# A change to a kernel

A Trainium2 kernel in raw Bass. Each change is traced through the code before it is run; then its result is given, and at the end why.

## The inputs

From the reference program:

~~~python
D_MODEL = 1024
BATCH = 1
SEQ = 512
DEPTH = 2
GRID_W = 64
CTX_LEN = 256
N_MOD = 9
D_FF = 2816
RMS_EPS = 1e-6
A_HEADS = 8
A_KV_HEADS = 2
A_HEAD_DIM = 64
WINDOW = 128
BLOCK = WINDOW
ROPE_BASE = 10000.0
B_HEADS = 4
B_DK = 64
B_DV = 128
B_GATE_RANK = 16
B_GATE_NORM = 16.0
B_CHUNK = 64
POOL_WINDOWS = (2, 4, 8, 16)
POOL_GROUP = D_MODEL // len(POOL_WINDOWS)
A_Q = A_HEADS * A_HEAD_DIM
A_KV = A_KV_HEADS * A_HEAD_DIM
B_QK = B_HEADS * B_DK
B_V = B_HEADS * B_DV
PROJ_SIZES = (A_Q, A_KV, A_KV, B_QK, B_QK, B_V, B_V, 2 * B_GATE_RANK)
PROJ_DIM = A_Q + 2 * A_KV + 2 * B_QK + 2 * B_V + 2 * B_GATE_RANK
MIX_OUT = A_Q + B_V
DEPTH_2 = 1
M_HEADS = 4
M_V_DIM = 128
M_QK_DIM = 64
M_CHUNK = 64
WINDOWS = (128, 512, 2048)
DILATIONS = (1, 4, 16)
ROT_DIM = A_HEAD_DIM // 4
ROPE_THETA = 500000.0
MIX_WIDTH = M_HEADS * M_V_DIM + A_HEADS * A_HEAD_DIM
IN_COLS = sum(IN_SPLITS)
HALF_STEP = 0.5
EPS = 1e-6
NEG_INF = -1e30
_drawn_inputs = setup_inputs
def setup_inputs(seed=0):
    out = dict(first_inputs(seed))
    for name, value in second_inputs(seed + 1).items():
        if name != "x":
            out[name + "_2"] = value
    return out
def setup_inputs(seed=0):
    import zlib
    import numpy as np
    out = dict(_drawn_inputs(seed))
    spreads = {}
    factors = {'b_mod': 3.782,
     'w_a2_f': 4.567,
     'b_a_f': 8.0,
     'w_a2_b': 3.524,
     'b_a_b': 8.0,
     'sink': 8.0,
     'gla_g': 7.691,
     'b_ada_2': 2.859,
     'g_ffn1_2': 8.0,
     'g_mix_2': 8.0,
     'g_q_2': 8.0,
     'g_k_2': 8.0,
     'g_mh_2': 64.0,
     'g_ffn2_2': 23.354,
     'g_final_2': 8.437}
    for name, (base, spread) in spreads.items():
        noise = np.random.default_rng([zlib.crc32(name.encode()), seed]).standard_normal(out[name].shape)
        drawn = base * np.exp(spread * noise) if base else spread * noise
        out[name] = jnp.asarray(drawn.astype(out[name].dtype))
    for name, factor in factors.items():
        out[name] = (out[name] * factor).astype(out[name].dtype)
    return out
~~~

## The kernel

This version passes the check below. Parts that the changes do not touch are left out, as marked.

~~~python
from collections import namedtuple
from contextlib import ExitStack
import numpy as np
import concourse.bass as bass
from concourse import mybir
F32 = mybir.dt.float32
F32R = mybir.dt.float32r
BF16 = mybir.dt.bfloat16
I32 = mybir.dt.int32
ALU = mybir.AluOpType
ACT = mybir.ActivationFunctionType
AXX = mybir.AxisListType.X
D = 1024
T = 512
# ... lines 15 to 20 left out
EPS = 1e-6
VS = 132
# ... lines 23 to 34 left out
MQ, MK, MV, MO, MG, DQ, DK, DV = 0, 2, 4, 8, 12, 13, 17, 21
NIN2 = 25
Tok = namedtuple("Tok", "sem value")
NONE = Tok(None, 0)
class Sig:
    def __init__(self, sem):
        self.sem, self.n = sem, 0
    def next(self, by=1):
        self.n += by
        return Tok(self.sem, self.n)
class Eng:
    def __init__(self, e):
        self.e, self.passed = e, {}
    def wait_ge(self, sem, value):
        if value > self.passed.get(id(sem), 0):
            self.e.wait_ge(sem, value)
            self.passed[id(sem)] = value
# ... lines 52 to 66 left out
        self.src, self.slot = src, P.slots[n % len(P.slots)]
        self.view = P.RAW[:, self.slot, :]
        self.landed = P.raw[self.slot].next(16)
        self.before, P.inslot[self.slot] = P.inslot[self.slot], self
        self.users = []
class Lent:
    def __init__(self, users):
        self.users = users
class LoadStep(Step):
    def __init__(self, ld):
        self.ld = ld
# ... lines 78 to 84 left out
    def __init__(self, P, name, view, src):
        self.view, self.src = view, src
        self.landed = P.s[name].next(16)
# ... lines 88 to 91 left out
        at = ring.places[ring.n % len(ring.places)]
        ring.n += 1
        self.ld = ld
        self.hi, self.lo = ring.WH[:, at, :], ring.WL[:, at, :]
        self.before, ring.at[at] = ring.at.get(at), self
# ... lines 97 to 100 left out
    def __init__(self, WH, WL, places):
        self.WH, self.WL, self.places, self.n, self.at = WH, WL, list(places), 0, {}
    def shrink(self, n):
        size = len(self.places)
        order = [self.places[(self.n - 2 + i) % size] for i in range(size)]
        self.places, self.n = order[:n], 2
        return order[n:], [self.at[at].used for at in order[n:]]
class Split(Step):
    def __init__(self, P, src, ring, loaded=None):
        self.load = None if loaded else LoadStep(Load(P, src))
        self.u = Unit(P, loaded or self.load.ld, ring)
# ... lines 112 to 124 left out
def dense(pe, out, u, ws, x, wide, first, last, done=NONE):
# ... lines 126 to 137 left out
        self.P = P
        for _ in range(3):
            self.landed = P.s["const"].next(16)
        P.consts = self.landed
        self.silu = [P.s["cond"].next() for _ in range(3)]
        P.cond = self.silu[-1]
    def sync(self, sp):
        P = self.P
# ... lines 146 to 159 left out
    def __init__(self, P, cond, dst):
        self.P, self.cond, self.dst = P, cond, dst
        self.done = P.s["sp_diag"].next()
    def vector(self, dve):
        P = self.P
# ... lines 165 to 169 left out
    def __init__(self, P, diag, half, bank, after=()):
        self.P, self.diag, self.bank, self.after = P, diag, bank, after
        self.dst = diag.dst[:, half * 512:(half + 1) * 512]
        self.summed, self.done = P.s["sp_mm"].next(), P.s["sp_out"].next()
    def tensor(self, pe):
        P = self.P
# ... lines 176 to 178 left out
        pe.e.matmul(P.banks[self.bank], P.ONE, self.dst, start=True, stop=True).then_inc(self.summed.sem, 1)
# ... lines 180 to 183 left out
    def __init__(self, P, blk, row):
        self.P, self.blk, self.row = P, blk, row
        self.conds = [P.CC, P.CX] if blk == 0 and row < 5 else [P.CC]
        self.src = [P.a["w_modt"][blk, row * 8 + f] for f in range(8)]
        self.ld, self.dots = {}, []
class ModLoad(LoadStep):
    def __init__(self, r, f):
        r.ld[f] = Load(r.P, r.src[f])
        super().__init__(r.ld[f])
class ModDot(Step):
    def __init__(self, P, row, f, view, landed, conds):
        self.P, self.row, self.f, self.view, self.landed, self.conds = P, row, f, view, landed, conds
        self.free = P.dotfree[row % 2]
        self.before = P.dotted
        self.spread = [P.spread, P.spread_x]
        self.dump = P.DUMP[:, :]
        self.done = [P.s["mod_dot"].next() for _ in conds]
        P.dotted = self.done[-1]
# ... lines 202 to 212 left out
    def __init__(self, P, k, view, landed, nf):
        self.P, self.k, self.view, self.landed, self.nf = P, k, view, landed, nf
        self.done = P.s["mod_mm"].next()
    def tensor(self, pe):
        P, k = self.P, self.k
# ... lines 218 to 223 left out
class ModDone(Step):
    def __init__(self, P, blk, row, nc, done, nf=0, mul=NONE):
        self.P, self.blk, self.row, self.done, self.nf, self.mul = P, blk, row, done, nf, mul
# ... lines 227 to 229 left out
        for _ in range(nc):
# ... lines 231 to 235 left out
        P.modt[self.i, self.jj] = self.ders[-1] or self.sums[-1]
    def vector(self, dve):
        P, jj, third, blk, row = self.P, self.jj, self.third, self.blk, self.row
        bias = P.vec("b_mod" if blk < 2 else "b_ada_2", (blk if blk < 2 else 0) * 72 + 8 * row, 8)
# ... lines 240 to 242 left out
        for j in range(len(self.sums)):
            nf = self.nf
            M, R = P.MOD[:, self.i, j, 8 * jj:8 * jj + 8], P.DER[:, self.i, :, 8 * j:8 * j + 8]
# ... lines 246 to 259 left out
    def __init__(self, P):
        self.P, self.before = P, P.rooted
        P.rooted = self.done = P.s["root"].next()
    def scalar(self, act):
        P = self.P
# ... lines 265 to 267 left out
    def __init__(self, P, w, full=False):
        self.P, self.w, self.full = P, w, full
        self.sq, self.add, self.free, self.ready = {}, {}, {}, {}
    def plan(self, k, ready):
        P = self.P
        self.free[k] = P.safree if k == 0 else P.sqfree[k % 2]
        self.ready[k] = ready
# ... lines 275 to 284 left out
        P, w = self.P, self.w
# ... lines 286 to 299 left out
        self.P, self.k, self.landed = P, k, landed
        self.free = before[k - 3] if k > 2 else NONE
        self.sq = P.s["sum_sq"].next()
        self.tile = (P.SA[:, :], P.SQ[:, 0, :], P.SQ[:, 1, :])[k % 3]
        before[k] = self.done = P.s["x_sum"].next()
# ... lines 305 to 323 left out
    def __init__(self, P, summed):
        self.P, self.newton = P, Newton(P, summed)
        P.factor = self.newton.done
    def scalar(self, act):
        P = self.P
        self.newton.scalar(act, P.R6[:, 0:128], P.banks[6][0:6, 256:384], 1024, P.EPSC[0:6, :])
    def vector(self, dve):
        P = self.P
        self.newton.vector(dve, P.R6[:, 0:128], P.R6[:, 128:256], P.banks[6][0:6, 256:384], 1024)
class Newton:
    def __init__(self, P, ss_ready):
        self.ready = ss_ready
        self.root = P.s["rs_act"].next()
        self.prod, self.half, self.done = (P.s["rs_dve"].next() for _ in range(3))
    def scalar(self, act, R, ss, width, eps):
        act.wait_ge(*self.ready)
        act.e.activation(R, ss, ACT.Abs_reciprocal_sqrt, scale=1.0 / width, bias=eps).then_inc(self.root.sem, 1)
# ... lines 341 to 348 left out
    def __init__(self, P, n, after=NONE, bank=3):
        self.P, self.n, self.after, self.bank = P, n, after, bank
    def tensor(self, pe):
        P = self.P
        pe.wait_ge(*self.after)
        for _ in range(self.n):
# ... lines 355 to 357 left out
        self.P, self.nq = P, nq
# ... lines 359 to 363 left out
        P.factor = self.newton.done
    def tensor(self, pe):
        P = self.P
        out = P.banks[7][0:6, 256:384]
        for i, (tile, ready) in enumerate(self.sat):
# ... lines 369 to 374 left out
        P = self.P
        self.newton.scalar(act, P.R6[:, 0:128], P.banks[7][0:6, 256:384], 1024, P.EPSC[0:6, :])
    def vector(self, dve):
        P = self.P
        self.newton.vector(dve, P.R6[:, 0:128], P.R6[:, 128:256], P.banks[7][0:6, 256:384], 1024)
class RstdSpread(Step):
    def __init__(self, P, nq):
        self.P, self.nq, self.ready, self.free = P, nq, P.factor, P.downfree
        P.rstd = self.done = P.s["rs_row"].next()
    def tensor(self, pe):
        P = self.P
# ... lines 386 to 392 left out
    def __init__(self, HH, HL, HC):
        self.HH, self.HL, self.HC = HH, HL, HC
        self.hi, self.lo = {}, {}
# ... lines 396 to 401 left out
    def __init__(self, P, mi, segs, h, after, ks=range(8), R=None):
        self.P, self.mi, self.segs, self.h, self.after = P, mi, segs, h, after
        self.R = [R] if R is not None else [P.banks[4], P.banks[5]]
        self.rstd = P.rstd
        self.order = [(n, k) for n in range(len(segs)) for k in ks]
        self.free, self.scaled = {}, {}
        for at in self.order:
# ... lines 409 to 413 left out
        P.downfree = self.scaled[self.order[-1]]
# ... lines 415 to 427 left out
        P, h = self.P, self.h
# ... lines 429 to 448 left out
        self.P, self.gname, self.sums, self.rstd = P, gname, sums, P.rstd
        self.done = []
# ... lines 451 to 456 left out
        P.downfree = self.done[-1]
# ... lines 458 to 462 left out
        P = self.P
# ... lines 464 to 477 left out
    def __init__(self, sums):
        self.sums = sums
# ... lines 480 to 482 left out
    def __init__(self, P, mi, k, ready):
        self.P, self.mi, self.k, self.ready = P, mi, k, ready
        self.hi, self.lo = P.ahead.hi[k, 0], P.ahead.lo[k, 0] = P.s["a_hi"].next(), P.s["a_lo"].next()
        self.gain = P.modt[mi, 1]
    def scalar(self, act):
        P, k = self.P, self.k
# ... lines 489 to 492 left out
    def __init__(self, of):
        self.of = of
    def vector(self, dve):
        of = self.of
        P, k = of.P, of.k
# ... lines 498 to 502 left out
        self.P, self.R, self.total = P, R, P.total
        self.summed = P.safree = P.s["rs_sum"].next()
        self.newton = Newton(P, self.summed)
        P.rstd = P.sqfree[0] = self.done = self.newton.done
        self.bankfree = P.biased
    def sum(self, pe):
        P = self.P
# ... lines 510 to 513 left out
        P = self.P
        self.newton.scalar(act, self.R, P.banks[7], 1024, P.EPSC)
    def vector(self, dve):
        P = self.P
# ... lines 518 to 520 left out
        self.P, self.mi, self.lds = P, mi, lds
        self.before, self.shift = P.biased, P.modt[mi, 0]
        self.part = [P.s["bias_dve"].next() for _ in range(8)]
# ... lines 524 to 526 left out
        at = [ld.slot for ld in lds]
        lo, step = min(at), abs(at[0] - at[1])
        self.view = P.RAW[:, lo:lo + step + 1:step, :]
        self.order = [at.index(lo), 1 - at.index(lo)]
    def vector(self, dve):
        P = self.P
# ... lines 533 to 544 left out
    def __init__(self, dot, bank=7):
        self.dot, self.bank = dot, bank
# ... lines 547 to 554 left out
    def __init__(self, dot, bank=7):
        self.dot, self.bank = dot, bank
        dot.P.biased = self.done = dot.P.s["bias_act"].next()
# ... lines 558 to 715 left out
    def __init__(self, up):
        self.up = up
# ... lines 718 to 759 left out
    def __init__(self, down, d):
        self.down, self.d = down, d
# ... lines 762 to 801 left out
    def sidebank(self):
        self.ns += 1
        b = self.side[self.ns % len(self.side)]
        return b, self.sidefree[b]
# ... lines 806 to 912 left out
    def __init__(self, P, x, hi, lo, ready, after=()):
        self.x, self.hi, self.lo, self.ready, self.after = x, hi, lo, ready, after
        self.hi_done, self.done = P.s["x_hi"].next(), P.s["x_lo"].next()
# ... lines 916 to 923 left out
    def __init__(self, P, name, pairs, after=()):
        self.pairs, self.after = pairs, after
        for _ in pairs:
            self.landed = P.s[name].next(16)
# ... lines 928 to 933 left out
    def __init__(self, P, dst, src, landed):
        self.dst, self.src, self.landed = dst, src, landed
        self.done = P.s["table"].next()
# ... lines 937 to 940 left out
    def __init__(self, MIX, MH, ML):
        views = lambda t: t if isinstance(t, list) else [t[:, k, :] for k in range(8)]
        self.MIX, self.MH, self.ML = MIX, views(MH), views(ML)
        self.hi, self.lo, self.order = {}, {}, []
class MixSplit(Step):
    def __init__(self, P, mix, ks, ready):
        self.mix, self.ks, self.ready = mix, ks, ready
        for k in ks:
            mix.hi[k], mix.lo[k] = P.s["m_hi"].next(), P.s["m_lo"].next()
            mix.order.append(k)
# ... lines 951 to 991 left out
    def __init__(self, P, h, g, WH, WL, split, zfree):
        self.P, self.h, self.g, self.WH, self.WL, self.split = P, h, g, WH, WL, split
        self.free = zfree.get(g - 2, NONE)
        self.out = P.wide[g % 2]
        self.done = P.s["group"].next()
# ... lines 997 to 1010 left out
    def __init__(self, P, prod, Z, zfree, ztile):
        self.prod, self.dst, self.used = prod, Z[:, prod.g % 2, :], ztile.get(prod.g - 2, NONE)
        self.done = zfree[prod.g] = P.s["pool_act"].next()
# ... lines 1014 to 1036 left out
    def __init__(self, P, mi, grp, o, bfree, sums):
        self.P, self.mi, self.grp, self.o, self.sums = P, mi, grp, o, sums
        self.k, self.b = 2 * grp.g + o, grp.bank[o]
        self.evac = bfree[self.b] = P.s["out_add"].next()
        sums.plan(self.k, self.evac)
# ... lines 1042 to 1310 left out
    def __init__(self, g, after):
        self.g, self.after = g, after
        self.t = [g.P.s["gla_z"].next() for _ in range(4)]
        g.masks, g.zeros = self.t[1], self.t[3]
# ... lines 1315 to 1362 left out
    def __init__(self, g, d):
        self.g, self.d, self.gate = g, d, g.gate[d]
        self.ln, self.done = g.P.s["gla_act"].next(), g.P.s["gla_dve"].next()
        g.logs[d] = self
# ... lines 1367 to 1377 left out
    def __init__(self, g, d, p):
        self.g, self.d, self.p, self.ready = g, d, p, g.logs[d].done
        self.done = g.P.s["gla_dve"].next()
        g.scan[d, p] = self
# ... lines 1382 to 1403 left out
    def __init__(self, g, d):
        self.g, self.d, self.q = g, d, g.exps[d]
        self.done = self.q.tq = g.P.s["gla_dve"].next()
# ... lines 1407 to 1411 left out
    def __init__(self, g, d):
        self.g, self.d, self.q = g, d, g.exps[d]
        self.exp = self.q.kexp = g.P.s["gla_act"].next()
# ... lines 1415 to 1419 left out
    def __init__(self, g, d):
        self.g, self.d, self.q = g, d, g.exps[d]
        self.done = self.q.tk = g.P.s["gla_dve"].next()
# ... lines 1423 to 1427 left out
    def __init__(self, g, d):
        self.g, self.d = g, d
        self.done = g.P.s["gla_act"].next()
        g.dec = self.done
# ... lines 1432 to 1453 left out
    def __init__(self, g, d):
        self.g, self.d, self.ready = g, d, g.ended[d]
        self.done = g.endexp[d] = g.P.s["gla_act"].next()
# ... lines 1457 to 1461 left out
    def __init__(self, g, d):
        self.g, self.d, self.ready = g, d, g.endexp[d]
        self.done = g.kedone[d] = g.P.s["gla_dve"].next()
# ... lines 1465 to 1531 left out
class GlaAtt(Step):
# ... lines 1533 to 1541 left out
    def tensor(self, pe):
# ... lines 1543 to 1547 left out
        for across in range(2):
            for d in range(2):
                for p in range(2):
                    for par in range(2):
# ... lines 1552 to 1555 left out
                        m = pe.e.matmul(P.banks[7][q, o:o + 64], g.KT[r, d, p, cl], g.QT[r, d, p, cl], start=True, stop=True,
                                        skip_group_check=True)
# ... lines 1558 to 1572 left out
class GlaOut(Step):
# ... lines 1574 to 1607 left out
    def scalar(self, act):
        g, B = self.g, self.B
        act.wait_ge(*self.done)
        act.e.activation(g.OG[:, B, :], g.P.banks[7], ACT.Copy).then_inc(self.kept.sem, 1)
        act.wait_ge(*self.kept)
        act.wait_ge(*self.efree)
        act.e.activation(g.E[:, B % 2, :], g.OG[:, B, :], ACT.Square).then_inc(self.sq.sem, 1)
    def vector(self, dve):
        g, B = self.g, self.B
        dve.wait_ge(*self.sq)
        dve.e.tensor_reduce(g.SS[:, 4 * B:4 * B + 4], g.E[:, B % 2, :].rearrange("p (h f) -> p h f", h=4), AXX,
                            ALU.add).then_inc(self.sum.sem, 1)
class GlaNewton(Step):
    def __init__(self, g):
        self.g = g
        self.newton = Newton(g.P, g.outs[3].sum)
        g.factor = self.newton.done
# ... lines 1625 to 1629 left out
    def __init__(self, g, B):
        self.g, self.B = g, B
        self.done = g.P.s["gla_dve"].next()
# ... lines 1633 to 1638 left out
class GlaNorm(Step):
# ... lines 1640 to 1645 left out
    def tensor(self, pe):
        g, P = self.g, self.g.P
        pe.wait_ge(*self.scaled)
# ... lines 1649 to 1658 left out
class NormedRope(Step):
    def __init__(self, pr, part, st, tiles):
        self.P, self.part, self.st, self.tiles = pr.P, part, st, tiles
        s = pr.P.s
        if part == 0:
            self.free = tiles.sqfree
# ... lines 1665 to 1678 stand in the diff
            st["turn"] = s["side_mm"].next()
            st["sin"] = pr.sidefree[self.b] = s["rope"].next()
            st["cos"] = s["rope"].next()
            st["done"] = tiles.tmpfree = s["rope"].next()
    def tensor(self, pe):
        P, st, ti = self.P, self.st, self.tiles
        if self.part == 1:
# ... lines 1686 to 1692 stand in the diff
            pe.e.matmul(P.banks[self.b], ti.PR[:, 0:128], st["x"], start=True, stop=True).then_inc(st["turn"].sem, 1)
    def scalar(self, act):
        P, st, ti = self.P, self.st, self.tiles
        if self.part == 0:
            act.wait_ge(*st["ready"])
# ... lines 1698 to 1722 stand in the diff
            dve.wait_ge(*self.tmpfree)
            dve.e.tensor_tensor(ti.TM, P.banks[self.b], ti.RT[:, 1, :], ALU.mult).then_inc(st["sin"].sem, 1)
            dve.e.tensor_tensor(x, x, ti.RT[:, 0, :], ALU.mult).then_inc(st["cos"].sem, 1)
            dve.wait_ge(*st["cos"])
            dve.e.tensor_tensor(x, x, ti.TM, ALU.add).then_inc(st["done"].sem, 1)
# ... lines 1728 to 1734 stand in the diff
class QGain(Step):
    def __init__(self, P, GQ8, after):
        self.P, self.GQ8, self.after = P, GQ8, after
        self.done = P.s["rope"].next()
    def vector(self, dve):
        for t in self.after:
# ... lines 1741 to 1748 stand in the diff
        self.MGL = P.at("MGL", [36, T], F32R, g + 2048)
        self.SELF = self.EM.rearrange("p (h n) -> p h n", n=128)
# ... lines 1751 to 1758 stand in the diff
        self.mdfree = {d: NONE for d in range(2)}
# ... lines 1760 to 1774 stand in the diff
        return 4 if h % 2 == 0 else 5
    def place(self, h, d, q):
        if d == 0:
# ... lines 1778 to 1782 left out
class MlTables(Step):
# ... lines 1784 to 1792 left out
    def gpsimd(self, pool):
# ... lines 1794 to 1798 left out
        pool.e.memset(m.V[:, :, :].rearrange("p j (h f) -> p (j h) f", f=VS)[:, :, 128:129], 1.0).then_inc(m.vone.sem, 1)
# ... lines 1800 to 1808 left out
class MlGates(Step):
    def __init__(self, m, ready):
        self.m, self.ready = m, ready
        self.t = [m.P.s["ml_act"].next() for _ in range(3)]
        m.gates = self.t[2]
    def scalar(self, act):
# ... lines 1815 to 1819 left out
        act.e.activation(m.EM, m.EM, ACT.Exp, scale=-1.0).then_inc(t[1].sem, 1)
        act.wait_ge(*t[1])
        act.e.activation(m.EM, m.EM, ACT.Ln, bias=1.0).then_inc(t[2].sem, 1)
# ... lines 1823 to 1826 left out
    def __init__(self, m):
        self.m = m
        self.t = [m.P.s["ml_dve"].next() for _ in range(4)]
        m.u = self.t[3]
# ... lines 1831 to 1842 left out
    def __init__(self, m):
        self.m = m
        self.t = [m.P.s["ml_dve"].next() for _ in range(3)]
        m.max = self.t[2]
# ... lines 1847 to 1854 left out
class MlFloor(Step):
    def __init__(self, m):
        self.m = m
        m.em = m.P.s["ml_act"].next()
    def scalar(self, act):
        m = self.m
        act.wait_ge(*m.max)
        act.e.activation(m.EM, m.EM, ACT.Exp, scale=-1.0).then_inc(m.em.sem, 1)
class MlTurnU(Step):
# ... lines 1864 to 1869 left out
    def tensor(self, pe):
# ... lines 1871 to 1873 left out
        for s in range(4):
            x = pe.e.transpose(m.P.banks[self.b][:, s * 36:s * 36 + 36], m.U[:, s * 128:(s + 1) * 128], m.P.ID[0:36, 0:36])
        x.then_inc(self.turned.sem, 1)
    def vector(self, dve):
        m = self.m
        dve.wait_ge(*self.turned)
        dve.e.tensor_copy(m.UT, m.P.banks[self.b][:, 0:144].rearrange("p (s h) -> p s h", h=36)).then_inc(self.copied.sem, 1)
# ... lines 1881 to 1889 stand in the diff
    def tensor(self, pe):
        m, h = self.m, self.h
        r = slice(32 * self.d, 32 * self.d + 4)
        pe.wait_ge(*m.sel)
        pe.wait_ge(*self.split.done)
        pe.wait_ge(*self.free)
        pe.e.matmul(m.P.banks[self.b], m.SEL[h][r, :], m.MGH[r, :], start=True, stop=False)
        pe.e.matmul(m.P.banks[self.b], m.SEL[h][r, :], m.MGL[r, :], start=False, stop=True).then_inc(self.spread.sem, 1)
# ... lines 1898 to 1904 stand in the diff
        m.opened = [m.P.s["ml_gate"].next() for _ in range(4)]
    def scalar(self, act):
        m = self.m
        for h in range(4):
            act.e.activation(m.O[:, h, :], m.O[:, h, :], ACT.Sigmoid).then_inc(m.opened[h].sem, 1)
class MlMask(Step):
# ... lines 1911 to 1915 left out
    def vector(self, dve):
        m, h = self.m, self.h
        dve.wait_ge(*m.landed)
        for d in range(2):
            dve.wait_ge(*m.bcast[h, d])
# ... lines 1921 to 1927 stand in the diff
        self.slot, self.free, self.diag, self.off = [], [], [], []
        for d in range(2):
            s = m.na % 6
            m.na += 1
            self.slot.append(s)
# ... lines 1933 to 1940 left out
    def scalar(self, act):
        m, h, j = self.m, self.h, self.j
        js = slice(j * 128, j * 128 + 128)
        act.wait_ge(*m.ut)
        for d in range(2):
# ... lines 1946 to 1955 stand in the diff
        self.b = (4 * self.h + self.j) % 2
        self.qkfree = m.qkfree[self.b]
        x.qk = m.P.s["ml_mm"].next()
        self.done = x.qk
    def tensor(self, pe):
        m, h = self.m, self.h
        p, r = h // 2, slice(64 * (h % 2), 64 * (h % 2) + 64)
        js = slice(self.j * 128, self.j * 128 + 128)
        pe.wait_ge(*m.qsplit[p].done)
        pe.wait_ge(*m.ksplit[p].done)
# ... lines 1966 to 1969 left out
        pe.e.matmul(m.P.banks[self.b], m.KL[r, p, js], m.QH[r, p, :], start=False, stop=True).then_inc(self.done.sem, 1)
class MlProd(Step):
    def __init__(self, m, x):
# ... lines 1973 to 1976 left out
        x.prod = self
    def full(self, d):
        j = self.x.j
        return slice(j * 128, T) if d == 0 else slice(0, (j + 1) * 128)
    def vector(self, dve):
# ... lines 1982 to 1988 stand in the diff
    def __init__(self, m, x):
        self.m, self.x = m, x
        self.free = {0: m.numfree[x.h % 2], 2: m.turnfree[x.h % 2]}
# ... lines 1992 to 1994 left out
    def tensor(self, pe):
# ... lines 1996 to 1998 left out
            pe.wait_ge(*self.free[j])
        for d in range(2):
# ... lines 2001 to 2007 stand in the diff
class MlTurnFloor(Step):
    def __init__(self, m, free):
        self.m, self.free = m, free
        self.turned = m.P.s["ml_mm"].next()
        m.floor = m.turnfree[0] = m.P.s["ml_dve"].next()
# ... lines 2013 to 2020 left out
    def vector(self, dve):
        m = self.m
        dve.wait_ge(*self.turned)
        dve.e.tensor_copy(m.EMT[:, :, :], m.P.banks[4][:, 0:144].rearrange("p (s h) -> p s h", h=36)).then_inc(m.floor.sem, 1)
# ... lines 2025 to 2047 left out
class MlQuot(Step):
# ... lines 2049 to 2055 left out
    def scalar(self, act):
# ... lines 2057 to 2059 left out
        for q in range(4):
            act.e.activation(m.TOK[h % 2][:, q * 128:(q + 1) * 128], m.num(h, 0, q), ACT.Identity,
                             scale=m.DEN[:, h, q:q + 1]).then_inc(self.first[q].sem, 1)
# ... lines 2063 to 2069 left out
    def __init__(self, m, quot):
        self.m, self.h, self.quot, self.free = m, quot.h, quot.done, m.sqrfree
        self.sq = m.P.s["ml_act"].next()
        self.done = m.sqrfree = m.P.s["ml_dve"].next()
# ... lines 2074 to 2082 left out
class MlRoot(Step):
# ... lines 2084 to 2094 left out
    def vector(self, dve):
        m, h = self.m, self.h
        r, v, ss, x = m.R[:, h, :], m.VV[:, h, :], m.SS[:, h, :], m.TOK[h % 2].rearrange("p (q f) -> p q f", f=128)
# ... lines 2098 to 2106 left out
    def __init__(self, m, root):
        self.m, self.h, self.scaled, self.free = m, root.h, root.done, m.turnfree[root.h % 2]
        self.turned = m.tokfree[self.h % 2] = m.P.s["ml_mm"].next()
        self.done = m.turnfree[self.h % 2] = m.P.s["ml_dve"].next()
# ... lines 2111 to 2134 left out
class DilScore(Step):
# ... lines 2136 to 2145 left out
    def tensor(self, pe):
# ... lines 2147 to 2152 left out
        def product(Q, K, first):
            for par in range(2):
                r = slice(64 * par, 64 * par + 64)
                m = pe.e.matmul(w.P.banks[4 + par], Q[r, j, n * 128:(n + 1) * 128], K[r, j, :], start=first, stop=True,
                                skip_group_check=not first)
# ... lines 2158 to 2186 left out
    def __init__(self, w, q):
        self.w, self.q, self.sc = w, q, w.score[q]
        for par in range(2):
            w.count[2 * q + par] = w.P.s["dil_cnt"].next()
# ... lines 2191 to 2292 left out
    def __init__(self, after):
        self.after = list(after)
# ... lines 2295 to 2307 left out
    def __init__(self, nc, ctx):
        super().__init__()
        self.nc, self.ctx = nc, ctx
# ... lines 2311 to 2313 left out
class Program:
# ... lines 2315 to 2357 left out
    def sb(self, ctx, name, shape, dt):
        self.address[name] = -(-self.nc.sbuf_base // 32) * 32
        return ctx.enter_context(self.nc.sbuf_tensor(name, shape, dt))
    def over_ring(self, name, shape, dt, offset):
        return self.nc.alloc_sbuf_tensor_at(self.name(name), shape, dt, offset=self.ring_at + offset)
    def at(self, name, shape, dt, address):
        return self.nc.alloc_sbuf_tensor_at(self.name(name), shape, dt, offset=address)
    def rooms(self, places):
        return [self.over_ring(f"ROOM{i}{part}", [128, 2, T], F32, part + i * 4096)[:, half, :]
                for i in places for part in (0, NUNIT * 4096) for half in range(2)]
    def name(self, s):
        return f"{s}_{self.stage}"
# ... lines 2370 to 2378 left out
    def add(self, step):
        self.steps.append(step)
        return step
# ... lines 2382 to 2384 left out
    def split(self, srcs):
        return [self.add(Split(self, src, self.ring)).u for src in srcs]
# ... lines 2387 to 2630 left out
    def out_projection(self, mi, w, MIX, ready, following):
        with self.scope() as ctx:
            self.add(Begin(ready))
            self.new_ring()
            MH, ML = (self.sb(ctx, self.name(n), [128, 8, T], F32R) for n in ("MH", "ML"))
# ... lines 2636 to 2678 left out
    def mixer_pool(self, mi, after, following):
        a = self.a
        with self.scope() as ctx:
            sb = lambda n, s: self.sb(ctx, self.name(n), s, F32)
            WP, M, Z = sb("WP", [128, 4, 2, 256]), sb("BAND", [128, 4, 4, 144]), sb("Z", [128, 2, 1024])
            WPH = self.sb(ctx, self.name("WPH"), [128, 4, 2, 256], F32R)
            WPL = self.at("WPL", [128, 4, 2, 256], F32R, self.address[self.name("WP")])
# ... lines 2686 to 2728 left out
    def mixer_ab(self, mi, after, following):
        a = self.a
        with self.scope() as outer:
# ... lines 2732 to 2734 left out
            KA, VA = sb("KA", [128, W]), sb("VA", [128, 6, 128])
# ... lines 2736 to 2738 left out
            QL, ML = rounded("QL", [128, 4, T], self.name("MIX")), rounded("ML", [128, 8, T], self.name("MIX"))
            ZG = self.ZG
            VV = sb("VV", [128, 6, 512])
            CB, WA = sb("CB", [128, 384], BF16), sb("WA", [64, 2, 256])
# ... lines 2743 to 2745 left out
            GN = [self.at(f"GN{d}", [128, 2, W], F32, high + d * 2 * W * 4) for d in range(2)]
            GA, SM = self.at("GA", [128, 2, W], F32, high + 4 * W * 4), self.at("SM", [128, W], F32, high + 6 * W * 4)
            with ExitStack() as ctx:
# ... lines 2749 to 2776 left out
                def evac(p):
                    ch, c0, c1 = p.ch, p.c0, p.c1
# ... lines 2779 to 2806 left out
                QH = rounded("QH", [128, 4, T], "RAW", 2 * 4096)
                w = Window(self, QH, QL, KH, KL, VA, CB, MIX, self.XT[:, 0:4, T:W], PP, PT, small)
                def queries(pr):
                    lent = [t for s in range(2, NRAW) for t in self.inslot[s].users]
# ... lines 2811 to 2821 left out
                order = [GZ, AV, AK] + list(range(GK, GR)) + [0, 1, 2, 3] + list(range(GR, GZ)) + [GQ, GQ + 1]
# ... lines 2823 to 2921 left out
    def mixer_hybrid(self, mi, after, following):
        a = self.a
        with self.scope() as outer:
            sb = lambda n, s, dt=F32: self.sb(outer, self.name(n), s, dt)
            rounded = lambda n, shape, address: self.at(n, shape, F32R, address)
            at = lambda n: self.address[n] if n in self.address else self.address[self.name(n)]
            MIX = sb("MIX", [128, 8, T])
# ... lines 2929 to 2942 stand in the diff
                gained = self.add(QGain(self, GQ8[:, 0:1], after)).done
                h = self.norm_split(ctx, mi, [(0, T, 0)], after)
                words = self.SQ[:, :, :].rearrange("p n t -> p (n t)")
# ... lines 2946 to 2953 stand in the diff
                qsplit, ksplit = w.qsplit, w.ksplit
                steps = self.dilated(w)
                self.add(LogExpTable())
                def normed_rope(X, XH, XL, i, gain, ready, splits):
                    st = {"x": X[:, i, :], "gain": gain, "ready": ready}
# ... lines 2959 to 2967 left out
                def gates(ready):
# ... lines 2969 to 2975 left out
                    yield
                    self.add(MlTurnU(m, pr))
                    m.mgsplit = self.add(HiLo(self, m.MG, m.MGH[:, :], m.MGL[:, :], [m.max]))
                def evac(p):
# ... lines 2980 to 2992 stand in the diff
                                                   bias=[self.VT[0:36, o + g:o + g + 1] for g in range(2)])))
                    elif ch < DK:
                        i = ch - DQ
                        self.follow(lag, normed_rope(DQt, QH, QL, i, GQ8[:, 0:1], out(DQt[:, i, :]), qsplit))
                    elif ch < DV:
                        i = ch - DK
                        self.follow(lag, normed_rope(DKt, KH, KL, i, self.vec("g_k_2"), out(DKt[:, i, :]), ksplit))
                    else:
                        self.follow(lag, token_major(DVt, ch - DV, 128, out(VB, after=[self.vbfree[0]]), w.turned))
                order = []
# ... lines 3003 to 3016 stand in the diff
            self.slots = list(range(NRAW))
            for s in range(2, NRAW):
# ... lines 3019 to 3040 stand in the diff
            if h and j == 1:
                quot[h - 1] = self.add(MlQuot(m, den[h - 1]))
            if r < 15:
                unit[r + 1] = self.add(MlWeights(m, (r + 1) // 4, (r + 1) % 4))
# ... lines 3045 to 3096 left out
    def plan(self):
        a = self.a
        X, XC = [(0, T, 0)], [(0, T, 0), (T, W, 1)]
# ... lines 3100 to 3107 left out
        over = self.ffn(2, X, a["ffn2_wi"][0], a["ffn2_wo"][0], over, first(a["ffn1_wi"][1]), 1, (0, 1, 2),
                        ahead=True, nxt=3, dot=(3, a["ffn1_wi"][1]))
        over = self.ffn(3, X, a["ffn1_wi"][1], a["ffn1_wo"][1], over, None, 1, (3, 4, 5, 6, 7, 8),
                        ahead=True, dot=(5, a["ffn2_wi"][1]))
# ... lines 3112 to 3159 left out
def constants():
# ... lines 3161 to 3169 left out
    for g, w in enumerate((2, 4, 8, 16)):
        lo, hi = np.maximum(t - w // 2, 0), np.minimum(t + (w - w // 2), T)
# ... lines 3172 to 3293 left out
~~~

## The check

Each version is built for the chip and then run in the instruction-level simulator with its race detector on. The run must end, and the outputs must be finite and agree with the reference within bounds. A version can fail by a data race, a semaphore race, a deadlock, NaN or inf, wrong values, a read of memory that it has not written, or a refusal by the build. The simulator fills memory that was never written with NaN and refuses most reads of bytes that still belong to an earlier tile.

## Change 1, to the kernel above

~~~diff
--- before.py
+++ after.py
@@ -1665,14 +1665,17 @@
             st["sq"] = s["nr_act"].next()
         elif part == 1:
             self.b, self.free = pr.sidebank()
-            self.rsfree = tiles.rsfree
-            st["sum"] = s["side_mm"].next()
+            st["at"] = tiles.n % 2
+            tiles.n += 1
+            self.rsfree = tiles.rsfree[st["at"]]
+            st["sum"] = tiles.sqfree = s["side_mm"].next()
             self.ln, st["root"] = s["nr_act"].next(), s["nr_act"].next()
-            self.prod, self.half = s["rope"].next(), s["rope"].next()
-            st["inv"] = tiles.sqfree = s["rope"].next()
+            self.prod, self.half, st["inv"] = (s["rope"].next() for _ in range(3))
             pr.sidefree[self.b] = self.prod
         elif part == 2:
-            st["scaled"] = tiles.rsfree = s["rope"].next()
+            self.b, self.free = pr.sidebank()
+            st["spread"] = tiles.rsfree[st["at"]] = s["side_mm"].next()
+            st["scaled"] = pr.sidefree[self.b] = s["rope"].next()
         else:
             self.b, self.free = pr.sidebank()
             self.tmpfree = tiles.tmpfree
@@ -1686,7 +1689,19 @@
             pe.wait_ge(*st["sq"])
             pe.wait_ge(*self.free)
             pe.wait_ge(*ti.landed)
-            pe.e.matmul(P.banks[self.b], ti.PR[:, 128:256], ti.SQ, start=True, stop=True).then_inc(st["sum"].sem, 1)
+            for n in range(4):
+                m = pe.e.matmul(P.banks[self.b][:, 2 * n:2 * n + 2], ti.SQ[:, n * 128:(n + 1) * 128], ti.PR[:, 128:256:64],
+                                start=True, stop=True)
+            m.then_inc(st["sum"].sem, 1)
+        elif self.part == 2:
+            pe.wait_ge(*st["inv"])
+            pe.wait_ge(*self.free)
+            for n in range(4):
+                for h in range(2):
+                    rs = ti.RS[:, st["at"], 2 * n + h:2 * n + h + 1].broadcast_to([128, 64])
+                    m = pe.e.matmul(P.banks[self.b][64 * h:64 * h + 64, n * 128:(n + 1) * 128], rs, P.ID, start=True,
+                                    stop=True, skip_group_check=True)
+            m.then_inc(st["spread"].sem, 1)
         elif self.part == 3:
             pe.wait_ge(*st["scaled"])
             pe.wait_ge(*self.free)
@@ -1698,25 +1713,28 @@
             act.wait_ge(*self.free)
             act.e.activation(ti.SQ, st["x"], ACT.Square).then_inc(st["sq"].sem, 1)
         elif self.part == 1:
+            r = ti.RS[:, st["at"], 0:8]
             act.wait_ge(*st["sum"])
             act.wait_ge(*self.rsfree)
-            act.e.activation(ti.RS, P.banks[self.b], ACT.Ln, scale=1.0 / 64, bias=P.EPSC).then_inc(self.ln.sem, 1)
+            act.e.activation(r, P.banks[self.b][:, 0:8], ACT.Ln, scale=1.0 / 64, bias=P.EPSC).then_inc(self.ln.sem, 1)
             act.wait_ge(*self.ln)
-            act.e.activation(ti.RS, ti.RS, ACT.Exp, scale=-0.5).then_inc(st["root"].sem, 1)
+            act.e.activation(r, r, ACT.Exp, scale=-0.5).then_inc(st["root"].sem, 1)
     def vector(self, dve):
         P, st, ti = self.P, self.st, self.tiles
-        x, r, v = st["x"], ti.RS, ti.SQ
+        x = st["x"]
         if self.part == 1:
+            r, v, ss = ti.RS[:, st["at"], 0:8], ti.RS[:, st["at"], 8:16], P.banks[self.b][:, 0:8]
             dve.wait_ge(*st["root"])
-            dve.e.scalar_tensor_tensor(v, P.banks[self.b], EPS * 64, r, ALU.add, ALU.mult).then_inc(self.prod.sem, 1)
+            dve.e.scalar_tensor_tensor(v, ss, EPS * 64, r, ALU.add, ALU.mult).then_inc(self.prod.sem, 1)
             dve.wait_ge(*self.prod)
             dve.e.scalar_tensor_tensor(v, v, -0.5 / 64, r, ALU.mult, ALU.mult).then_inc(self.half.sem, 1)
             dve.wait_ge(*self.half)
             dve.e.scalar_tensor_tensor(r, v, 1.5, r, ALU.add, ALU.mult).then_inc(st["inv"].sem, 1)
         elif self.part == 2:
-            dve.wait_ge(*st["inv"])
+            dve.wait_ge(*st["spread"])
+            dve.wait_ge(*st["ready"])
             dve.wait_ge(*ti.gained)
-            dve.e.scalar_tensor_tensor(x, x, st["gain"], r, ALU.mult, ALU.mult).then_inc(st["scaled"].sem, 1)
+            dve.e.scalar_tensor_tensor(x, x, st["gain"], P.banks[self.b], ALU.mult, ALU.mult).then_inc(st["scaled"].sem, 1)
         elif self.part == 3:
             dve.wait_ge(*st["turn"])
             dve.wait_ge(*ti.landed)
@@ -1728,7 +1746,8 @@
 class RopeTiles:
     def __init__(self, SQ, RS, TM, RT, PR, landed, gained):
         self.SQ, self.RS, self.TM, self.RT, self.PR, self.landed, self.gained = SQ, RS, TM, RT, PR, landed, gained
-        self.sqfree = self.rsfree = self.tmpfree = NONE
+        self.sqfree = self.tmpfree = NONE
+        self.rsfree, self.n = [NONE, NONE], 0
 class LogExpTable(Step):
     def scalar(self, act):
         act.e.preload_act_table_set("natural_log_exp_and_others")
@@ -1741,8 +1760,10 @@
             dve.wait_ge(*t)
         dve.e.tensor_scalar(self.GQ8, self.P.vec("g_q_2"), 0.125, None, ALU.mult).then_inc(self.done.sem, 1)
 class Mlstm:
-    def __init__(self, P, Q, K, V, O, G, UT, MIX, kept):
+    def __init__(self, P, Q, K, V, O, G, UT, EMT, MS, MIX, kept, lent):
         self.P, self.Q, self.K, self.V, self.O, self.MIX, self.UT = P, Q, K, V, O, MIX, UT
+        self.EMT, self.side, self.proj = EMT, None, {}
+        self.DEN, self.SS, self.R, self.VV = (MS[:, :, a:b] for a, b in ((0, 8), (8, 12), (12, 16), (16, 20)))
         self.U, self.MG, self.EM, self.B = (G[0:36, i, :] for i in range(4))
         g, x = P.address[P.name("G")], P.address["XT"]
         self.ONES, self.MGH = P.SA[0:36, 0:T], P.at("MGH", [36, T], F32R, P.address["SA"])
@@ -1751,8 +1772,9 @@
         sel = P.at("SEL", [36, W + TC], F32R, x + (5 * W + T) * 4)
         self.SEL = [sel[:, (h // 2) * W + h % 2 * 128:(h // 2) * W + h % 2 * 128 + 128] for h in range(4)]
         self.MKD = P.XT[:, 4, T:W].rearrange("p (d t) -> p d t", d=2)
-        kept = P.rooms(sorted(kept))
-        self.MD, self.TOK, self.SQR = kept[0:2], kept[4:6], kept[6]
+        kept, lent = P.rooms(sorted(kept)), lent
+        self.TOK, self.SQR = kept[4:6], kept[6]
+        self.MB, self.MD, self.A = lent[0:2], lent[2:4], lent[4:8]
         self.scan, self.bcast, self.unit, self.mask, self.out = {}, {}, {}, {}, {}
         self.na = 0
         self.afree = {s: NONE for s in range(6)}
@@ -1760,15 +1782,15 @@
         self.qkfree = [[NONE], [NONE]]
         self.numfree, self.turnfree = [NONE, NONE], [NONE, NONE]
         self.tokfree, self.sqrfree = [NONE, NONE], NONE
-    def tiles(self, ctx, QH, QL, KH, KL):
+    def queries(self, QH, QL, KH, KL):
+        self.QH, self.QL, self.KH, self.KL = QH, QL, KH, KL
+    def tiles(self, ctx):
         P = self.P
         sb = lambda n, s, dt=F32: P.sb(ctx, P.name(n), s, dt)
-        self.QH, self.QL, self.KH, self.KL = QH, QL, KH, KL
-        mb = sb("MB", [128, 8, T])
-        self.MB = [mb[:, i, :] for i in range(8)]
-        self.A = sb("A", [128, 6, T])
-        self.EMT, stats = sb("EMT", [128, 4, 36]), sb("MS", [128, 4, 20])
-        self.DEN, self.SS, self.R, self.VV = (stats[:, :, a:b] for a, b in ((0, 8), (8, 12), (12, 16), (16, 20)))
+        sb("KEEP", [128, 2 * T + 256 + 32])
+        mb, a = sb("MB", [128, 6, T]), sb("A", [128, 2, T])
+        self.MB = self.MB + [mb[:, i, :] for i in range(6)]
+        self.A = self.A + [a[:, i, :] for i in range(2)]
     def main(self, h):
         return 2 if h % 2 == 0 else 6
     def extra(self, h):
@@ -1881,9 +1903,10 @@
 class MlBroadcast(Step):
     def __init__(self, m, h, d):
         self.m, self.h, self.d, self.b = m, h, d, m.main(h) + d
-        self.split, self.free = m.mgsplit, m.numfree[h % 2]
+        self.split, self.free = m.mgsplit, m.numfree[h % 2] if h else m.side[d]
         self.spread = m.P.s["ml_mm"].next()
         self.done = m.P.s["ml_act"].next()
+        self.after = m.lentfree if h == 0 else []
         m.bcast[h, d] = self.done
         if d == 1:
             m.numfree[h % 2] = self.done
@@ -1898,7 +1921,9 @@
     def scalar(self, act):
         m, h = self.m, self.h
         act.wait_ge(*self.spread)
-        act.e.activation(m.MB[self.d * 4 + self.h], m.P.banks[self.b], ACT.Copy).then_inc(self.done.sem, 1)
+        for t in self.after:
+            act.wait_ge(*t)
+        act.e.activation(m.MB[2 * self.h + self.d], m.P.banks[self.b], ACT.Copy).then_inc(self.done.sem, 1)
 class MlSigmoid(Step):
     def __init__(self, m):
         self.m = m
@@ -1921,7 +1946,7 @@
             dve.wait_ge(*self.free[d])
             mk = m.MKD[:, d:d + 1, :].broadcast_to([128, 4, 128])
             dve.e.tensor_tensor(m.MD[d].rearrange("p (n t) -> p n t", t=128),
-                                m.MB[d * 4 + h].rearrange("p (n t) -> p n t", t=128), mk, ALU.add).then_inc(self.done[d].sem, 1)
+                                m.MB[2 * h + d].rearrange("p (n t) -> p n t", t=128), mk, ALU.add).then_inc(self.done[d].sem, 1)
 class MlWeights(Step):
     def __init__(self, m, h, j):
         self.m, self.h, self.j = m, h, j
@@ -1946,10 +1971,10 @@
             s, ub = self.slot[d], m.UT[:, j, 32 * d + h:32 * d + h + 1]
             act.wait_ge(*m.mask[h].done[d])
             act.wait_ge(*self.free[d])
-            act.e.activation(m.A[:, s, js], m.MD[d][:, js], ACT.Exp, bias=ub, scale=-1.0).then_inc(self.diag[d].sem, 1)
+            act.e.activation(m.A[s][:, js], m.MD[d][:, js], ACT.Exp, bias=ub, scale=-1.0).then_inc(self.diag[d].sem, 1)
             o = self.span(d)
             if o.stop > o.start:
-                act.e.activation(m.A[:, s, o], m.MB[d * 4 + h][:, o], ACT.Exp, bias=ub, scale=-1.0).then_inc(self.off[d].sem, 1)
+                act.e.activation(m.A[s][:, o], m.MB[2 * h + d][:, o], ACT.Exp, bias=ub, scale=-1.0).then_inc(self.off[d].sem, 1)
 class MlScore(Step):
     def __init__(self, m, x):
         self.m, self.h, self.j = m, x.h, x.j
@@ -1982,7 +2007,7 @@
         m, x = self.m, self.x
         dve.wait_ge(*x.qk)
         for d in range(2):
-            a = m.A[:, x.slot[d], self.full(d)]
+            a = m.A[x.slot[d]][:, self.full(d)]
             dve.wait_ge(*x.off[d])
             dve.e.tensor_tensor(a, a, m.P.banks[self.b][:, self.full(d)], ALU.mult).then_inc(self.done[d].sem, 1)
 class MlSum(Step):
@@ -2001,7 +2026,7 @@
             pe.wait_ge(*self.x.prod.done[d])
             for q in range(j, 4) if d == 0 else range(j + 1):
                 b, i = m.place(h, d, q)
-                x = pe.e.matmul(m.P.banks[b][:, i * VS:i * VS + 129], m.A[:, self.x.slot[d], q * 128:(q + 1) * 128],
+                x = pe.e.matmul(m.P.banks[b][:, i * VS:i * VS + 129], m.A[self.x.slot[d]][:, q * 128:(q + 1) * 128],
                                 m.V[:, j, h * VS:h * VS + 129], start=i == 0 and j == (2 if b == m.extra(h) else 0),
                                 stop=True, skip_group_check=True)
         x.then_inc(self.done.sem, 1)
@@ -2929,14 +2954,14 @@
             MQt, MKt, MVt, MOt = sb("MQt", [128, 2, T]), sb("MKt", [128, 2, T]), sb("MVt", [128, 4, 4 * VS]), MIX[:, 0:4, :]
             DQt, DKt, DVt = MIX[:, 4:8, :], sb("DKt", [128, 4, T]), sb("DVt", [128, 4, 512])
             G, UT = sb("G", [36, 4, T]), sb("UT", [128, 4, 36])
-            stats = sb("NM", [128, 2, 2, 8])
+            stats, EMT, MS = sb("NM", [128, 2, 2, 8]), sb("EMT", [128, 4, 36]), sb("MS", [128, 4, 20])
             lent = [t for s in range(2, NRAW) for t in self.inslot[s].users]
             self.slots = [0, 1]
             QH, KH = (rounded(n, [128, 4, T], at("RAW") + (2 + 2 * i) * 4096) for i, n in enumerate(("QH", "KH")))
             QL, KL = rounded("QL", [128, 4, T], at("MIX") + 8192), rounded("KL", [128, 4, T], at("DKt"))
             places, freed = self.ring.shrink(3)
-            m = Mlstm(self, MQt, MKt, MVt, MOt, G, UT[:, :, :], MIX, self.ring.places)
             rooms = self.rooms(places)
+            m = Mlstm(self, MQt, MKt, MVt, MOt, G, UT[:, :, :], EMT, MS, MIX, self.ring.places, rooms)
             with ExitStack() as ctx:
                 RT, PR, GQ8 = (self.sb(ctx, self.name(n), s, F32) for n, s in (("RT", [128, 2, T]), ("PR", [128, 256]), ("GQ8", [128, 32])))
                 tables = self.add(PoolLoad(self, "hy_in", [(RT[:, :, :], a["rope2"]), (PR[:, :], a["perm2"])], after)).landed
@@ -2946,8 +2971,8 @@
                 table = self.add(PoolLoad(self, "dil_in", [(words[:, T:T + 960], a["dil"])], list(self.sqfree))).landed
                 CB, CM = words[:, T:2 * T].bitcast(BF16), words[:, 2 * T:2 * T + 448].bitcast(BF16)
                 VB = self.SQ[:, 0, 0:T]
-                TMP = self.sb(ctx, self.name("TMP"), [128, 3, T], F32)
-                ti = RopeTiles(TMP[:, 0, :], TMP[:, 1, :], TMP[:, 2, :], RT, PR, tables, gained)
+                TMP, RS = self.sb(ctx, self.name("TMP"), [128, 2, T], F32), self.sb(ctx, self.name("RS"), [128, 2, 16], F32)
+                ti = RopeTiles(TMP[:, 0, :], RS, TMP[:, 1, :], RT, PR, tables, gained)
                 pr = Proj(self, h, (0, 1), (2, 3))
                 lag = []
                 w = Dilated(self, QH, QL, KH, KL, DVt, MIX, self.XT[:, 0:4, T:W], CB, CM, table, rooms, freed, stats)
@@ -2980,13 +3005,13 @@
                     ch = p.ch
                     out = lambda dst, f=ACT.Copy, **kw: self.add(Evac(pr, p, dst, f, **kw)).done
                     if ch < MK:
-                        self.evacd = out(MQt[:, ch - MQ, :])
+                        m.proj["q", ch - MQ] = self.evacd = out(MQt[:, ch - MQ, :])
                     elif ch < MV:
-                        self.evacd = out(MKt[:, ch - MK, :], scale=0.125)
+                        m.proj["k", ch - MK] = self.evacd = out(MKt[:, ch - MK, :], scale=0.125)
                     elif ch < MO:
                         self.follow(lag, token_major(MVt, ch - MV, VS, out(VB, after=[self.vbfree[0]])))
                     elif ch < MG:
-                        self.evacd = out(MOt[:, ch - MO, :])
+                        m.proj["o", ch - MO] = self.evacd = out(MOt[:, ch - MO, :])
                     elif ch == MG:
                         o = VOFF["gate_bias_2"]
                         self.follow(lag, gates(out([G[0:36, g, :] for g in range(2)], ACT.Identity, after=after,
@@ -3003,14 +3028,14 @@
                 for i in range(4):
                     order += [DQ + i, DK + i, DV + i, MG if i == 0 else MV + i - 1]
                 order += [MV + 3] + list(range(MO, MG)) + [MQ, MK, MQ + 1, MK + 1]
-                self.projection(pr, a["w_in_2"], order, lambda ch: [(0, T)], evac, lag, between=lambda: next(steps, None))
-                for _ in steps:
+                m.queries(rounded("MQH", [128, 2, T], at("RT")), rounded("MQL", [128, 2, T], at("MQt")),
+                          rounded("MKH", [128, 2, T], at("TMP")), rounded("MKL", [128, 2, T], at("MKt")))
+                ahead = self.mlstm_ahead(m, w, pr, steps, ks=[qsplit, ksplit])
+                self.projection(pr, a["w_in_2"], order, lambda ch: [(0, T)], evac, lag, between=lambda: next(ahead, None))
+                for _ in ahead:
                     pass
-                self.add(MlSigmoid(m))
-                self.add(LogExpTable())
             self.add(Begin([self.group, self.turned, self.evacd, qsplit[3].done, ksplit[3].done]))
-            m.tiles(outer, sb("MQH", [128, 2, T], F32R), rounded("MQL", [128, 2, T], at("MQt")),
-                    sb("MKH", [128, 2, T], F32R), rounded("MKL", [128, 2, T], at("MKt")))
+            m.tiles(outer)
             high = [rounded(f"MH{i}", [128, 4, T], at(n)) for i, n in enumerate(("MQt", "DKt"))]
             mix = Mix(MIX, [high[k // 4][:, k % 4, :] for k in range(8)], rounded("ML", [128, 8, T], at("MIX")))
             self.mlstm(m, w, mix, a["w_out_2"])
@@ -3019,22 +3044,35 @@
                 self.inslot[s] = Lent([w.score[15].scored])
             self.out_products(mi, a["w_out_2"], mix, {}, following, 8, a["w_gu2_2"])
         return [self.over]
+    def mlstm_split(self, m, p, query, ready):
+        x, hi, lo, splits = (m.Q, m.QH, m.QL, m.qsplit) if query else (m.K, m.KH, m.KL, m.ksplit)
+        splits[p] = self.add(HiLo(self, x[:, p, :], hi[:, p, :], lo[:, p, :], ready))
+    def mlstm_ahead(self, m, w, pr, steps, ks):
+        yield from steps
+        while ("o", 3) not in m.proj:
+            yield
+        m.qsplit, m.ksplit = {}, {}
+        m.lentfree, m.side = [w.pv[15].done], [pr.sidefree[b] for b in pr.side]
+        self.add(MlFloor(m))
+        for d in range(2):
+            self.add(MlBroadcast(m, 0, d))
+        self.add(MlTurnFloor(m, w.score[15].exp + [w.quot[3].done]))
+        yield
+        self.add(MlMask(m, 0))
+        self.add(MlSigmoid(m))
+        self.add(LogExpTable())
+        m.unit[0, 0] = self.add(MlWeights(m, 0, 0))
+        yield
+        while ("k", 0) not in m.proj:
+            yield
+        for query, name in ((True, "q"), (False, "k")):
+            self.mlstm_split(m, 0, query, [m.proj[name, 0]] + [x[3].done for x in ks])
     def mlstm(self, m, w, mix, w_out):
-        m.qsplit, m.ksplit = {}, {}
-        def split(p, query):
-            x, hi, lo, splits = (m.Q, m.QH, m.QL, m.qsplit) if query else (m.K, m.KH, m.KL, m.ksplit)
-            splits[p] = self.add(HiLo(self, x[:, p, :], hi[:, p, :], lo[:, p, :], []))
+        split = lambda p, query: self.mlstm_split(m, p, query, [])
         mixed = lambda k, ready: self.add(MixSplit(self, mix, [k], [ready]))
         unit, last, den, quot, square, root, out = {}, {}, {}, {}, {}, {}, {}
         m.numfree[1] = m.turnfree[1] = w.quot[3].done
-        for d in range(2):
-            self.add(MlBroadcast(m, 0, d))
-        self.add(MlMask(m, 0))
-        split(0, True)
-        split(0, False)
-        unit[0] = self.add(MlWeights(m, 0, 0))
-        self.add(MlFloor(m))
-        self.add(MlTurnFloor(m, w.score[15].exp + [w.quot[3].done]))
+        unit[0] = m.unit[0, 0]
         for r in range(16):
             h, j = r // 4, r % 4
             self.add(MlScore(m, unit[r]))
~~~

### Trace

1. The hunks, in order.
- NormedRope init: the row sum goes to one of two `RS` slots (`tiles.n % 2`). `sqfree` becomes the sum matmul. Part 2 takes a side bank and a `side_mm` token.
- NormedRope tensor: the sum is four matmuls into eight columns. Part 2 adds eight matmuls that spread `RS` over a bank.
- NormedRope scalar/vector: Newton runs on `[128,8]`. Part 2 reads PSUM.
- RopeTiles: `rsfree` is a pair.
- Mlstm: `EMT` and `MS` are passed in. `MB[0:2]`, `MD` and `A[0:4]` lie in rooms lent by Dilated.
- tiles: `KEEP`, six `MB` and two `A`.
- MlBroadcast: bank frees come from `m.side` for head 0, plus `lentfree`. `MB` is indexed `2*h+d`, and `A` is a list.
- mixer_hybrid: `MQH` at `RT`, `MKH` at `TMP`, tokens in `m.proj`, and `mlstm_ahead` as `between`.
- mlstm: Floor, head-0 broadcast, mask, Sigmoid, first weights and the first splits run ahead of `Begin`.

2. Sum matmul. `lhsT = ti.SQ[:, n*128:(n+1)*128]` has K = 128 features and M = 128 tokens. `ti.PR[:, 128:256:64]` gives columns 128 and 192, `[128,2]`. The old form used columns 128:256 as a 128-wide head-sum matrix, so one column per 64-wide head suffices. Outputs are columns 0:2, 2:4, 4:6 and 6:8. Each `start=True` clears bits over the bank but not data, as the Trainium skill's PSUM page states, and nothing accumulates afterwards. The values survive.

3. Spread matmul. For n=0, h=0 the stationary is column 0 broadcast to 64 and the moving operand is `P.ID`, so out[m,t] = rs[t] in partitions 0:64, columns 0:128. For n=3, h=1 it is column 7 into partitions 64:128, columns 384:512. Column 2n+h matches the sum's layout. The output starts at partition 64 with 64 columns, a legal column tile. The DVE instruction then has `x` in SBUF and one PSUM tensor, with a pointer gain. One PSUM tensor input is allowed.

4. Can the `RS` slots race? First item: at=0. ACT waits `rsfree[0]` = NONE, Ln waits sum, Exp waits ln, DVE waits root, and prod, half and inv are each waited on. PE waits `inv`. Third item: at=0 again, and `rsfree[0]` is the first item's `spread`, provided its part 2 was constructed before. A two-item gap separates them, while the passing single slot already needed part 2 built before the following part 1. `v` in columns 8:16 is written after `root`, itself after the older spread. Ordered.

5. `SQ` free: the only remaining reader is the sum matmul, since `v` moved to `RS`. `sqfree = st["sum"]` covers it. The part-1 side bank is read by Ln, then by prod after root, so `sidefree = self.prod` covers both. The part-2 bank is read by the scaling, and `sidefree = st["scaled"]` covers that. `dve.wait_ge(*st["ready"])` orders x.

6. Room lists. `shrink(3)` returns the places given up. `rooms` makes four per place, and at least eight are needed. `MB` has 2+6 = 8 entries for indices 0..7, and `A` has 4+2 = 6 for slots 0..5. Kept rooms now serve only `TOK` and `SQR`, so the ahead work does not write the ring still used by the projection. The ring's size is in left-out lines.

7. Who still reads the lent rooms? `yield from steps` adds all Dilated work first. ACT waits `w.pv[15].done` before `MB[0]` is written. `MD` waits `m.bcast`, and `A[0:2]` waits the mask. All are downstream. Whether any Dilated step after pv[15] touches a room is left out.

8. PSUM for head 0. `main(0)=2`, so banks 2 and 3, with `m.side` = the frees of `pr.side` (2,3). The snapshot is made after MO+3 is evacuated. The last rope item (DK+3) was started seven chunks earlier and MV+3 four chunks earlier, so their side-bank parts should be built. Bank 4 for MlTurnFloor waits score[15].exp and quot[3].done as before. MlScore, on banks 0 and 1, stays behind `Begin`.

9. `MQH` over `RT` and `MKH` over `TMP`: both are 2*T words, and the two tiles are exactly `[128,2,T]`. Splits wait `m.proj[name,0]` and both `x[3].done`, which follow the last rope add, the last reader of `TM`, and the multiply by `RT` before it. `SQ` was last read before that chain. `P.name` finds both addresses. The lows overwrite `MQt` and `MKt` as before.

10. Do later tiles overlap these? After the inner stack closes, `KEEP` takes (1024+256+32)*4 = 5248 B, which is RT 4096 + PR 1024 + GQ8 128. `MB` adds 12288 and `A` 4096, so the end is 21632. `TMP` was allocated after `norm_split(ctx, ...)`. A high/low pair of `[128,8,T]` would be 32768 B, putting `TMP` at 38016 or above, clear. The allocation inside norm_split is left out. In the projection, space changes by 576+320+128-2048, a decrease.

11. MlSigmoid moved earlier. It reads `m.O[:, h, :]` with no wait, and an ACT evacuation appears to write it. Formerly MQ, MK, MQ+1 and MK+1 evacuations stood between. Each waits a matmul that waits for an older bank to be free, so MO+3 was ordered through MK. Now the guard is `while ("o", 3) not in m.proj`, which is only presence in a dict; MlSigmoid never waits on that token. One yield later Sigmoid is added. The broadcasts' `spread` waits carry MO+3's evacuation only if MK's matmul, which waits for that bank, comes before them on TensorE. ScalarE is a strict FIFO by the Trainium skill, but this kernel waits between dependent ACT instructions (`act.wait_ge(*self.ln)`). If Dilated's steps end before MK's matmul, O[:,3] has no semaphore between its write and its read. If they end later, the chain exists. Evac, `projection`'s call rate and the number of Dilated steps are left out, so this stays open.

12. Moved order on the others. MlFloor waits `m.max`. MlTurnFloor writes `EMT`, now allocated before. The ahead weights use Exp after LogExpTable. `m.unit[0, 0]` is read by `mlstm`. `turnfree[0]` is set by the floor and not overwritten before head 0's MlSum steps are built, since only index 1 is assigned at the start of `mlstm`. `numfree[0]` is the second broadcast's done. Token order equals add order. No cycle is seen: everything awaited ahead was queued earlier.

13. Weighing. The arithmetic, slots and aliases close. The one serious candidate is the unguarded Sigmoid over O[:,3], a data race only if the steps run out early; next comes the unseen use of lent rooms. The riskiest new access otherwise is `MB[0]` in a lent room, closed by `m.lentfree` holding `w.pv[15].done`. The forecast is a pass, with a data race as the main alternative.

Verdict before the run: it passes the check (chance of passing: 60 in 100).

### Result

The version passed the check. It also gave the right result on a Trainium2 chip.

## Why change 1 passed

A near version failed with a data race:

~~~text
RaceCondition: Single-core race (core 0)
WRITE(MB_9) without proper synchronization with prior op READ(MQH_9_106) which is PE instruction #12209, but this WRITE is only synchronized with PE instructions through #12204.
Prior Instruction I-16307 :  PE Matmult out=[dt.float32@ps0_set+512:[[1024, 128], [1, 512]]] in=[dt.float32r@MQH_9_106_set:[[1024, 64], [1, 512]], dt.float32r@MKL_9_109_set+384:[[1024, 64], [1, 128]]] start_tensor_calc=False stop_tensor_calc=True tile_size=(64, 128) tile_position=(0, 0)  update:S[s_ml_mm]++1
[cut]
~~~

From that version to this one:

~~~diff
--- before.py
+++ after.py
@@ -1788,4 +1788,5 @@
         P = self.P
         sb = lambda n, s, dt=F32: P.sb(ctx, P.name(n), s, dt)
+        sb("KEEP", [128, 2 * T + 256 + 32])
         mb, a = sb("MB", [128, 6, T]), sb("A", [128, 2, T])
         self.MB = self.MB + [mb[:, i, :] for i in range(6)]
~~~

`MQH` is no longer a tile of its own. The change places it with `rounded("MQH", [128, 2, T], at("RT"))`, inside a scope that closes before `m.tiles(outer)` allocates. The first query split fills its first half before `Begin`, and every `MlScore` up to head 3 still reads one of its halves. The next allocation would therefore start at `RT`. `sb("KEEP", [128, 2 * T + 256 + 32])` takes those 5248 bytes (4096 + 1024 + 128 for `RT`, `PR` and `GQ8`), so `MB` and `A` start behind them.

The near version lacks only that line. There `mb[:, 0, :]` covers the first 2048 bytes of `MQH`, which are `m.QH[:, 0, :]`. The message names a write of `MB_9` unordered with a PE read of `MQH_9_106`. The read takes partitions 0 to 63 and `MKL` from element 384, so it fits head 0, j = 3. The writer is likely `MlBroadcast` of head 1, d = 0, since `2 * self.h + self.d` is 2 and that entry is `mb[:, 0, :]`. Its `self.after` is empty for `h` above 0, and no printed wait there names the scores.

The code's allocation order and the message decide this: two names over the same bytes need an ordering or separate places.

The trace in hindsight. Step 10 decided it: `KEEP` spans 5248 bytes, `MB` and `A` end at 21632, and both sums recount. Step 13 nevertheless names `MB[0]` and `m.lentfree` as the riskiest access, and no step says what `MB` would overwrite without `KEEP`. The doubt in step 11 is settled for this build: the race detector accepted Sigmoid over `O[:,3]`, though the printed lines do not show which ordering covers it. The unseen use of lent rooms in step 7 is settled likewise. Steps 6, 7, 8 and 11 rested on left-out lines. The place of `TMP` at 38016 or above in step 10 was a guess about `norm_split`, and the closing claim of step 12 that everything awaited was queued earlier was unproved. The chip run gave the right result.

To carry over. When a tile is placed by address over a scope that closes while the tile is still live, add up what the next allocations in the outer scope cover, and find the line that reserves those bytes or the wait that orders the new writer.
